# A change to a kernel

A Trainium2 kernel in raw Bass. Each change is traced through the code before it is run; then its result is given, and at the end why.

## The inputs

From the reference program:

~~~python
D_MODEL = 1024
BATCH = 1
SEQ = 2048
DEPTH = 1
DEC_BATCH = 8
DEC_SEQ = 4
PAST_LEN = 512
PAGE_SIZE = 128
H_A = 4
DH_A = 64
DV_A = 2 * DH_A
W_A = H_A * DV_A
H_B = 8
DH_B = 64
W_B = H_B * DH_B
Q_BLOCK = 128
EPS = 1e-6
NEG_INF = -1e30
FORGET_BIAS = 3.0
_SIZES = (2 * H_A * DH_A, 2 * H_A * DH_A, W_A, W_A, W_B, W_B, W_B, H_B, W_B, D_MODEL, D_MODEL)
D_IN = sum(_SIZES)
kernel_name = 'diff_fox_gated_hybrid_step'
_drawn_inputs = setup_inputs
def setup_inputs(seed: int = 0) -> dict:
    key = jax.random.key(seed)
    ks = jax.random.split(key, 32)
    n_pages = PAST_LEN // PAGE_SIZE
    n_used = DEC_BATCH * n_pages
    n_pool = n_used + (n_used + 3) // 4
    def nrm(k, shape, s=1.0):
        return s * jax.random.normal(k, shape, jnp.float32)
    return {
        'x_prompt': nrm(ks[0], (BATCH, SEQ, D_MODEL)),
        'x_sample': nrm(ks[1], (DEC_BATCH, DEC_SEQ, D_MODEL)),
        'cache_a_k': nrm(ks[2], (DEPTH, n_pool, PAGE_SIZE, 2, H_A, DH_A)),
        'cache_a_v': nrm(ks[3], (DEPTH, n_pool, PAGE_SIZE, H_A, DV_A)),
        'cache_b_k': nrm(ks[4], (DEPTH, n_pool, PAGE_SIZE, H_B, DH_B)),
        'cache_b_v': nrm(ks[5], (DEPTH, n_pool, PAGE_SIZE, H_B, DH_B)),
        'cache_b_logf': jax.nn.log_sigmoid(FORGET_BIAS + nrm(ks[6], (DEPTH, n_pool, PAGE_SIZE, H_B))),
        'page_table': jax.random.permutation(ks[7], n_pool)[:n_used].reshape(DEC_BATCH, n_pages).astype(jnp.int32),
        'c_prompt': nrm(ks[8], (BATCH, D_MODEL)),
        'c_sample': nrm(ks[9], (DEC_BATCH, D_MODEL)),
        'w_ada': nrm(ks[10], (DEPTH, D_MODEL, 3 * D_MODEL), D_MODEL ** -0.5),
        'b_ada': nrm(ks[11], (DEPTH, 3 * D_MODEL), 0.1),
        'w_in': nrm(ks[12], (DEPTH, D_MODEL, D_IN), D_MODEL ** -0.5),
        'b_f': FORGET_BIAS + nrm(ks[13], (DEPTH, H_B), 0.5),
        'g_q_a': 1.0 + nrm(ks[14], (DEPTH, DH_A), 0.02),
        'g_k_a': 1.0 + nrm(ks[15], (DEPTH, DH_A), 0.02),
        'g_q_b': 1.0 + nrm(ks[16], (DEPTH, DH_B), 0.02),
        'g_k_b': 1.0 + nrm(ks[17], (DEPTH, DH_B), 0.02),
        'lambda_q1': nrm(ks[18], (DEPTH, DH_A), 0.1),
        'lambda_k1': nrm(ks[19], (DEPTH, DH_A), 0.1),
        'lambda_q2': nrm(ks[20], (DEPTH, DH_A), 0.1),
        'lambda_k2': nrm(ks[21], (DEPTH, DH_A), 0.1),
        'g_sub_a': 1.0 + nrm(ks[22], (DEPTH, DV_A), 0.02),
        'w_out_a': nrm(ks[23], (DEPTH, W_A, D_MODEL), W_A ** -0.5),
        'w_out_b': nrm(ks[24], (DEPTH, W_B, D_MODEL), W_B ** -0.5),
        'w_o': nrm(ks[25], (DEPTH, D_MODEL, D_MODEL), D_MODEL ** -0.5),
    }
def setup_inputs(seed=0):
    import zlib
    import numpy as np
    out = dict(_drawn_inputs(seed))
    spreads = {}
    factors = {'cache_b_logf': 4.401,
     'g_q_a': 8.0,
     'g_k_a': 3.031,
     'g_q_b': 8.0,
     'g_k_b': 2.83,
     'lambda_q2': 5.886,
     'lambda_k2': 4.073,
     'g_sub_a': 8.0}
    for name, (base, spread) in spreads.items():
        noise = np.random.default_rng([zlib.crc32(name.encode()), seed]).standard_normal(out[name].shape)
        drawn = base * np.exp(spread * noise) if base else spread * noise
        out[name] = __import__('jax').numpy.asarray(drawn.astype(out[name].dtype))
    for name, factor in factors.items():
        out[name] = (out[name] * factor).astype(out[name].dtype)
    return out
~~~

## The kernel

This version passes the check below. Parts that the changes do not touch are left out, as marked.

~~~python
from contextlib import ExitStack
import numpy as np
import concourse.bass as bass
from concourse import mybir
P = 128
F32 = mybir.dt.float32
F32R = mybir.dt.float32r
BF16 = mybir.dt.bfloat16
I32 = mybir.dt.int32
ALU = mybir.AluOpType
ACT = mybir.ActivationFunctionType
AX = mybir.AxisListType
ds = bass.ds
# ... lines 14 to 16 left out
NB, NT = 8, 4
SR = NB * NT
HA, HB, DH, DVA = 4, 8, 64, 128
W = 512
NPG, PG = 4, 128
# ... lines 22 to 24 left out
GROUP = 4
# ... lines 26 to 36 left out
    def __init__(self, sem, base=0):
        self.sem, self.base, self.n = sem, base, 0
# ... lines 39 to 79 left out
    def sb(name, shape, dt=F32):
        return ctx.enter_context(nc.sbuf_tensor(f"{tag}_{name}", shape, dt))
    def ps(name, shape, dt=F32):
        return ctx.enter_context(nc.psum_tensor(f"{tag}_{name}", shape, dt))
    def sem(name):
        k.sems.append(nc.alloc_semaphore(f"{tag}_{name}"))
        return k.sems[-1]
# ... lines 87 to 97 left out
    def dram(name, shape, dt=F32):
# ... lines 99 to 112 left out
    k.pages = sb("pages", [1, NB * NPG], I32)
    k.lf = sb("lf", [P, NPG, NB, HB])
    k.ident = sb("ident", [P, P])
    k.ident_b = sb("ident_b", [P, P], BF16)
    k.mask_k = sb("mask_k", [P, P], BF16)
    k.mask_q = sb("mask_q", [P, P], BF16)
# ... lines 119 to 132 left out
def head(k):
    nc, t = k.nc, k.t
    RING, NG, NC = 3, HALF // GROUP, NB + 1
# ... lines 136 to 142 left out
    N = NG * KD
    with ExitStack() as ctx:
        sb, ps, sem = tools(k, ctx, "head")
# ... lines 146 to 170 left out
        ss_done, mean_done, rstd_done, xn_done, turned, hf_done, hi_act, hi_dve, lo_done = (
# ... lines 172 to 175 left out
        with nc.Block() as block:
# ... lines 177 to 204 left out
            def _(pool):
# ... lines 206 to 210 left out
                g.affine_select(out=k.ident[:], in_=k.ident[:], compare_op=ALU.not_equal, fill=1.0,
                                base=0, pattern=[[-1, P]], channel_multiplier=1).then_inc(made, 1)
# ... lines 213 to 220 left out
                g.affine_select(out=k.ident_b[:], in_=k.ident_b[:], compare_op=ALU.not_equal, fill=1.0,
                                base=0, pattern=[[-1, P]], channel_multiplier=1)
                g.affine_select(out=k.mask_k[:], in_=k.mask_k[:], compare_op=ALU.is_ge, fill=NEG,
                                base=0, pattern=[[-1, P]], channel_multiplier=1)
                g.affine_select(out=k.mask_q[:], in_=k.mask_q[:], compare_op=ALU.is_ge, fill=NEG,
                                base=0, pattern=[[1, P]], channel_multiplier=-1)
# ... lines 227 to 232 left out
            def _(act):
                a = nc.scalar
                for n, name in enumerate(("lambda_q1", "lambda_k1", "lambda_q2", "lambda_k2")):
                    act.dma_start(lam_in[:, n, :], t[name].to_broadcast([P, DH])).then_inc(lam_loaded, 16)
# ... lines 237 to 240 left out
                for j in range(6):
                    tile = bias[SR * j:SR * j + NC, :] if j < 4 else gate_bias[SR * (j - 4):SR * (j - 4) + NC, :]
                    act.dma_start(tile, t["b_ada"][0:1, CB * j:CB * j + CB].to_broadcast([NC, CB])).then_inc(bias_loaded, 16)
# ... lines 244 to 256 left out
                for n in range(N):
# ... lines 258 to 263 left out
                    if on_act(n):
                        a.activation(k.h_hi[:, kt, g * CB:(g + 1) * CB], ps_t[:, n % 4, :], ACT.Identity, scale=sc, bias=sh).then_inc(hi_act, 1)
            @block.vector
            def _(dve):
# ... lines 268 to 278 left out
                for g in range(NG):
                    dve.wait_ge(ss_done, (g + 1) * GROUP)
                    v.tensor_scalar(rstd[:, g, :], ss[:, g, :], 1.0 / D, EPS, ALU.mult, ALU.add).then_inc(mean_done, 1)
# ... lines 282 to 286 left out
                v.tensor_scalar(rstd_s, ss_s, 1.0 / D, EPS, ALU.mult, ALU.add).then_inc(mean_done, 1)
# ... lines 288 to 298 left out
                v.tensor_scalar(bias[2 * SR:P, :], bias[2 * SR:P, :], 1.0, None, ALU.add).then_inc(one_added, 1)
                dve.wait_ge(one_added, 1)
                dve.wait_ge(w_used, KD)
                v.tensor_tensor(ada[:], acc[:], bias[:], ALU.add).then_inc(ada_done, 1)
                dve.wait_ge(ada_turned, 1)
                blocks = [(out, 4 * h, small[:].rearrange("p (i c) -> p i c", i=4)[:, :, groups[2 * o + h]])
# ... lines 305 to 308 left out
                for n in range(N):
# ... lines 310 to 312 left out
                    if on_act(n):
                        dve.wait_ge(hi_act, act_high(n))
                    else:
                        v.tensor_copy(hi, hf[:, n % 3, :]).then_inc(hi_dve, 1)
                        dve.wait_ge(hi_dve, dve_high(n))
                    v.tensor_tensor(k.h_lo[:, kt, g * CB:(g + 1) * CB], hf[:, n % 3, :], hi.bitcast(F32), ALU.subtract).then_inc(lo_done, 1)
                dve.wait_ge(gate_used, KD)
                v.tensor_tensor(gate[:], acc[0:2 * SR, :], gate_bias[:], ALU.add).then_inc(gate_done, 1)
# ... lines 321 to 377 left out
    sb, _, sem = tools(k, ctx, "side")
    m = Store()
    m.tile = tile
    m.at = sample_views(m.tile)
# ... lines 382 to 387 left out
        sem(n) for n in ("pool_step", "dve_step", "listed", "made", "spread", "done", "filled", "rows_made", "stored"))
# ... lines 389 to 406 left out
        last = v.tensor_scalar(m.bits[:, n:n + 1], m.row[:, 0:1], bits, None, ALU.bitwise_and)
# ... lines 408 to 410 left out
        last = v.tensor_scalar(out, m.bits[0:R4, n:n + 1], scale, None, ALU.mult)
# ... lines 412 to 418 left out
        last = v.tensor_scalar(m.pos_t[:, h, :], m.column[:], SLOPES[h] / 2, None, ALU.mult)
# ... lines 420 to 430 left out
    g, at, step = k.nc.gpsimd, m.at, Tally(m.pool_step)
    def select(ap, pattern, cm, base, fill, op=ALU.is_ge):
        step.inc(g.affine_select(out=ap, in_=ap, compare_op=op, fill=fill, base=base, pattern=pattern, channel_multiplier=cm))
        step.wait(pool)
    pool.wait_ge(m.stored, 2 * POS * 16)
    g.iota(at.past.bitcast(I32), pattern=[[1, PAST]], base=-PAST, channel_multiplier=0)
# ... lines 437 to 458 left out
    v, at, step = k.nc.vector, m.at, m.step
# ... lines 460 to 464 left out
        last = v.tensor_scalar(m.bits[:, n:n + 1], m.row[:, 0:1], bits, None, ALU.bitwise_and)
# ... lines 466 to 468 left out
        last = v.tensor_scalar(out, m.bits[:, n:n + 1], scale, None, ALU.mult)
# ... lines 470 to 495 left out
        last = v.tensor_copy(at.sel[:, c, :, :], m.match[:, c, :].unsqueeze(1).to_broadcast([P, NB, SR]))
    last.then_inc(m.spread, 1)
def side_ended(k, m, pool):
    g, at, step = k.nc.gpsimd, m.at, Tally(m.done)
    pool.wait_ge(m.spread, 1)
    pattern = [[-1, NB], [1, NB], [0, NT]]
    for ap, fill in ((at.new, NEG), (at.sel[:, 0, :, :], 0.0), (at.sel[:, 1, :, :], 0.0)):
        ap = ap.rearrange("p b k -> p (b k)")
        step.inc(g.affine_select(out=ap, in_=ap, compare_op=ALU.is_equal, fill=fill, base=0, pattern=pattern, channel_multiplier=0))
# ... lines 505 to 507 left out
def later_rows(k, ctx, ps):
    sb, _, sem = tools(k, ctx, "later")
# ... lines 510 to 518 left out
    (e.raw_loaded, e.ss_done, e.mean_done, e.rstd_done, e.xn_done, e.turned, e.hf_done, e.hi_act, e.hi_dve, e.lo_done) = (
        sem(n) for n in ("raw_loaded", "ss_done", "mean_done", "rstd_done", "xn_done", "turned", "hf_done", "hi_act",
# ... lines 521 to 530 left out
    for kt, rows in enumerate(weight_rows(k, C_VA)):
# ... lines 532 to 538 left out
def later_mean(k, e, dve, g):
    dve.wait_ge(e.ss_done, GROUP * (g + 1))
    k.nc.vector.tensor_scalar(e.rstd[:, g, :], e.ss[:, g, :], 1.0 / D, EPS, ALU.mult, ALU.add).then_inc(e.mean_done, 1)
# ... lines 542 to 547 left out
        last = k.nc.vector.tensor_scalar(e.x[g][:, j, :], e.x[g][:, j, :], e.rstd[:, g, j:j + 1], None, ALU.mult)
    last.then_inc(e.xn_done, 1)
def later_turn(k, e, pe, n):
    g, kt = n // KD, n % KD
    if kt == 0:
        pe.wait_ge(e.xn_done, g + 1)
    if n >= 2:
        pe.wait_ge(e.hf_done, n - 1)
        if later_on_act(n - 2):
            pe.wait_ge(e.hi_act, later_act_high(n - 2))
    for j in range(GROUP):
        last = k.nc.tensor.transpose(e.ps[:, n % 2, j * P:(j + 1) * P], e.x[g][:, j, kt * P:(kt + 1) * P], k.ident[:])
    last.then_inc(e.turned, 1)
def later_high(k, e, act, n):
    g, kt = n // KD, n % KD
# ... lines 563 to 568 left out
    if later_on_act(n):
        k.nc.scalar.activation(k.h_hi[:, kt, cols], src, ACT.Identity, scale=sc, bias=sh).then_inc(e.hi_act, 1)
def later_low(k, e, dve, n):
    g, kt = n // KD, n % KD
# ... lines 573 to 575 left out
    if later_on_act(n):
        dve.wait_ge(e.hi_act, later_act_high(n))
    else:
        k.nc.vector.tensor_copy(hi, e.hf[:, n % 2, :]).then_inc(e.hi_dve, 1)
        dve.wait_ge(e.hi_dve, later_dve_high(n))
# ... lines 581 to 587 left out
    for kt in kts:
# ... lines 589 to 598 left out
    sb, _, sem = tools(k, ctx, "forget")
# ... lines 600 to 611 left out
def forget_constants(k, f, pool):
# ... lines 613 to 616 left out
    g.affine_select(out=f.tri[:], in_=f.tri[:], compare_op=ALU.is_ge, fill=0.0, base=0, pattern=[[1, P]], channel_multiplier=-1)
    g.iota(f.pos[:], pattern=[[P, TILES]], base=0, channel_multiplier=1).then_inc(f.made, 1)
def forget_add(k, f, dve):
    dve.wait_ge(f.loaded, 16)
    k.nc.vector.tensor_tensor(f.x[:], k.logf[:], f.b_f[:].unsqueeze(1).to_broadcast([P, TILES + 1, HB]), ALU.add).then_inc(f.x_done, 1)
# ... lines 622 to 652 left out
        last = v.tensor_tensor_scan(f.incl[:, h, :], f.ones[:, 0:TILES], total[:, h, :], 0.0, ALU.mult, ALU.add)
# ... lines 654 to 664 left out
        last = k.nc.tensor.transpose(ps[:, (2 + g) * P:(3 + g) * P], flat[:, g * P:(g + 1) * P], k.ident[:])
    last.then_inc(f.turned, 1)
def forget_rows_high(k, f, act, ps):
    act.wait_ge(f.turned, 1)
    k.nc.scalar.activation(f.rows[HI][:], ps[:, 2 * P:4 * P].rearrange("p (g c) -> p g c", g=2), ACT.Copy).then_inc(f.hi_done, 1)
def forget_rows_low(k, f, dve, ps):
    dve.wait_ge(f.hi_done, 1)
# ... lines 672 to 682 left out
def project(k, half):
# ... lines 684 to 717 left out
    with ExitStack() as ctx:
        sb, ps, sem = tools(k, ctx, f"proj{half}")
# ... lines 720 to 757 left out
        with nc.Block() as block:
# ... lines 759 to 801 left out
            def _(sp):
# ... lines 803 to 806 left out
                for n, name in enumerate(g_names):
                    sp.dma_start(gains[:, n, :], t[name].to_broadcast([P, DH])).then_inc(g_loaded, 16)
# ... lines 809 to 828 left out
                for n, (c, j, kind, b) in enumerate(tiles):
# ... lines 830 to 846 left out
                    if half and n == 2:
                        sp.dma_start(bias.b_f[:], t["b_f"].to_broadcast([P, HB])).then_inc(bias.loaded, 16)
# ... lines 849 to 879 left out
            def _(act):
                act.sem_inc(z_read, R)
                def keep_w(c, par, at):
                    act.wait_ge(w_split, c * KD + KD)
                    for part in (HI, LO):
                        act.dma_start(k.w_split[at, part].rearrange("o p a n -> p o a n"),
                                      w_parts[part][par].unsqueeze(1).bitcast(F32)).then_inc(w_stored[par], 16)
# ... lines 887 to 953 left out
            def _(dve):
# ... lines 955 to 991 left out
                for n, (c, j, kind, b) in enumerate(tiles):
# ... lines 993 to 1013 left out
                    if kind in "qk":
                        step.inc(nc.vector.reduce_sum(ss[0:pn, :], si.rearrange("p (u d) -> p u d", d=DH), AX.X))
                        step.wait(dve)
                        nc.vector.tensor_scalar(rstd[0:pn, :], ss[0:pn, :], 1.0 / DH, EPS, ALU.mult, ALU.add).then_inc(mean_done, 1)
# ... lines 1018 to 1120 left out
    k.first_km, k.first_v = sb("km", [P, 2, SEQ]), sb("v", [P, 2, TILES, DVA])
# ... lines 1122 to 1124 left out
def att_buffers(k, ctx):
    _, _, sem = tools(k, ctx, "map")
# ... lines 1127 to 1129 left out
    a.qm = sb("qm", [P, 2, SEQ], F32R)
    a.k2 = [sb("k2_0", [P, 2, SEQ], F32R)]
    q2, qm, k2 = (x[:].rearrange("p m s -> p (m s)") for x in (a.q2, a.qm, a.k2[0]))
    a.km, a.v_hi, a.v_lo = [k.first_km[:]], [k.first_v[:, HI, :, :]], [k.first_v[:, LO, :, :]]
# ... lines 1134 to 1150 left out
def load_b(k, sp, u):
# ... lines 1152 to 1156 left out
    q2, k2, qm, km = both2[:, 0, :], both2[:, 1, :], bothm[:, 0, :], bothm[:, 1, :]
# ... lines 1158 to 1176 left out
def load_km(k, sp, h):
# ... lines 1178 to 1180 left out
    sp.dma_start(a.km[b][0:DH, :, :].bitcast(F32), unit(k.k_lo)).then_inc(a.k_in[b], 16)
def load_ones(k, sp, b):
    for m in range(2):
        sp.dma_start(k.att.km[b][DH:DH + 2, m, :].bitcast(F32), k.pick_rows[0:2]).then_inc(k.att.ones_in[b], 16)
# ... lines 1185 to 1190 left out
    sb, _, sem = tools(k, ctx, "gate")
# ... lines 1192 to 1200 left out
RING = 3
# ... lines 1202 to 1225 left out
def gates_and_maxima(k):
# ... lines 1227 to 1231 left out
    before = [0]
# ... lines 1233 to 1238 left out
    SLOTS = 3
# ... lines 1240 to 1244 left out
    due, at = [], START
# ... lines 1246 to 1255 left out
    with ExitStack() as ctx:
        sb, ps, sem = tools(k, ctx, "max")
# ... lines 1258 to 1264 left out
        s_ps = ps("s_ps", [P, SLOTS, 1024])
        stored = [sem(f"stored{i}") for i in range(R)]
        z_done, z_read = sem("z_done"), sem("z_read")
        s_done, max_done, sum_done, over_done, scaled, log_done, neg_done, turned, hi_done, lo_done, shift_stored = (
            sem(n) for n in ("s_done", "max_done", "sum_done", "over_done", "scaled", "log_done", "neg_done", "turned", "hi_done",
                             "lo_done", "shift_stored"))
        end_step = sem("end_step")
        with nc.Block() as block:
            @block.sync
            def _(sp):
# ... lines 1275 to 1281 left out
                for n, (c, j) in enumerate(tiles):
                    if n:
                        store(n - 1)
                    while ahead < len(loads):
# ... lines 1286 to 1289 left out
                        if free:
                            sp.wait_ge(s_done, free)
# ... lines 1292 to 1297 left out
                    if n == NZ - TAIL:
                        assert ahead == len(loads) and upto[n - 1] == NT_
                        sp.wait_ge(s_done, NT_)
# ... lines 1301 to 1307 left out
            def _(act):
# ... lines 1309 to 1328 left out
                for n in range(NZ):
# ... lines 1330 to 1345 left out
                    if n == NZ - TAIL + 1:
                        act.wait_ge(turned, 1)
                        nc.scalar.activation(rows[HI][:], s_ps[:, 0, 0:2 * P].rearrange("p (g c) -> p g c", g=2), ACT.Copy).then_inc(hi_done, 1)
# ... lines 1349 to 1358 left out
            def _(dve):
                def top(x):
                    i, u, qh, kh, qt = tasks[x]
                    dve.wait_ge(s_done, x + 1)
                    nc.vector.tensor_reduce(neg_top[:, kh, u, qt:qt + 1], s_ps[:, x % SLOTS, 0:width[x]], AX.X, ALU.max,
# ... lines 1364 to 1368 left out
                for n in range(NZ):
# ... lines 1370 to 1378 left out
                    if n == NZ - TAIL:
# ... lines 1380 to 1393 left out
                        nc.vector.tensor_tensor(sums[:, 0, :, late], sums[:, 0, :, late], sums[:, 1, :, late], ALU.add).then_inc(over_done, 1)
                        dve.wait_ge(log_done, 1)
                        nc.vector.tensor_tensor(shift[:, 0:NA, :], shift[:, 0:NA, :], logs[:], ALU.subtract).then_inc(neg_done, 1)
                        dve.wait_ge(hi_done, 1)
                        nc.vector.tensor_tensor(rows[LO][:], s_ps[:, 0, 0:2 * P].rearrange("p (g c) -> p g c", g=2),
# ... lines 1399 to 1401 left out
            def _(pe):
                def score(x):
# ... lines 1404 to 1415 left out
                    q2, qm = a.max_q2[:, at:at + P], a.max_qm[:, at:at + P]
                    for c0 in range(0, width[x], 512):
                        w = min(512, width[x] - c0)
                        diag = qh == kh and c0 + w == width[x]
                        o = s_ps[:, x % SLOTS, c0:c0 + w]
                        k2 = a.max_k2[:, key % RING * 1024 + c0:key % RING * 1024 + c0 + w]
                        km = a.max_km[key % RING][:, c0:c0 + w]
                        if u < NA:
                            nc.tensor.matmul(o, q2, k2, start=True, stop=False)
                            last = nc.tensor.matmul(o, qm[0:AQ], km[0:AQ], start=False, stop=not diag)
                        else:
                            last = nc.tensor.matmul(o, qm[0:AB], km[0:AB], start=True, stop=not diag)
                        if diag:
                            last = nc.tensor.matmul(s_ps[:, x % SLOTS, width[x] - P:width[x]], k.ident_b[:], k.mask_k[:], start=False, stop=True)
                    last.then_inc(s_done, 1)
                x = 0
                h_parts = [k.h_hi, k.h_lo]
                for n, (c, j) in enumerate(tiles):
# ... lines 1434 to 1436 left out
                    if n == NZ - TAIL + 1:
                        pe.wait_ge(neg_done, 1)
                        flat = shift[:].rearrange("p u t -> p (u t)")
                        for g in range(2):
                            last = nc.tensor.transpose(s_ps[:, 0, g * P:(g + 1) * P], flat[:, g * P:(g + 1) * P], k.ident[:])
# ... lines 1442 to 1448 left out
                    if j < HALF:
                        terms = three_terms(range(KD))
                        product = (nc.tensor.matmul(zn, h_parts[hp][:, kt, rows_j], right(wp, kt), start=m == 0, stop=m == 3 * KD - 1)
                                   for m, ((hp, kt), (wp, _)) in enumerate(terms))
# ... lines 1453 to 1460 left out
def attention_a(k):
# ... lines 1462 to 1464 left out
    NGR = TILES // GROUP
    steps = [(h, g, kt) for h in range(HA) for g in range(NGR) for kt in (*range(4 * g, 4 * g + 4), *range(4 * g))]
    N, NH = len(steps), len(steps) // HA
    AHEAD, PR, CR, HR, LATE = 3, 4, 3, 4, 2
    PLACES = 3
    ends = [n for n in range(N) if n + 1 == N or steps[n + 1][1] != steps[n][1]]
    group_of = lambda n: steps[n][0] * NGR + steps[n][1]
    width = lambda n: 512 - P * max(0, steps[n][2] - 4 * steps[n][1])
# ... lines 1473 to 1475 left out
    AUG = DH + 2
    with ExitStack() as ctx:
        sb, ps, sem = tools(k, ctx, "att_a")
        pf = sb("pf", [P, PR, 2, 512])
        pc = sb("pc", [P, CR, 512])
        p_hi, p_lo = sb("p_hi", [P, HR, 512], F32R), sb("p_lo", [P, HR, 512], F32R)
        o_t = sb("o_t", [P, 2, 512])
        o = sb("o", [P, 4, GROUP, dv])
        s_ps = ps("s_ps", [P, PLACES, 2, 512])
        acc = ps("acc", [P, 2, 512])
        pages_in, lf_in = sem("pages_in"), sem("lf_in")
        s_done, p_done, diff_done, hi_act, hi_dve, split_done, pv_done = (
            sem(n) for n in ("s_done", "p_done", "diff_done", "hi_act", "hi_dve", "split_done", "pv_done"))
        acc_read, turned_done, o_done = sem("acc_read"), sem("turned_done"), sem("o_done")
        stored = [sem(f"stored{i}") for i in range(4)]
        with nc.Block() as block:
            @block.sync
            def _(sp):
                def store(G):
                    h, g = G // NGR, G % NGR
                    sp.wait_ge(o_done, G + 1)
                    sp.dma_start(o_out[:, g * GROUP:(g + 1) * GROUP, h * dv:(h + 1) * dv], o[:, G % 4, :, :]).then_inc(stored[G % 4], 16)
# ... lines 1498 to 1501 left out
                for e in ends:
                    h, g, _ = steps[e]
                    G = group_of(e)
                    sp.wait_ge(s_done, e + 1)
# ... lines 1506 to 1509 left out
                    if g == NGR - 1 and h + 2 < HA:
                        sp.wait_ge(p_done, e + 1)
                        load_k2(k, sp, h + 2)
                        load_km(k, sp, h + 2)
                        sp.wait_ge(pv_done, e + 1)
                        load_v(k, sp, h + 2)
                    if g == NGR - 1 and h + 2 == HA:
                        sp.wait_ge(pv_done, e + 1)
                        load_b(k, sp, 0)
                store(HA * NGR - 1)
                for s in range(4):
                    sp.wait_ge(stored[s], 16 * HA * NGR // 4)
            @block.gpsimd
            def _(pool):
                cache_f = t["cache_b_logf"].rearrange("z n r h -> (z n) r h")
                pool.dma_start(k.pages[:], t["page_table"].rearrange("b n -> (b n)").unsqueeze(0)).then_inc(pages_in, 16)
                pool.wait_ge(pages_in, 16)
                with pool.Fori(0, NB) as b:
                    for g in range(NPG):
                        pg = pool.value_load(k.pages[0:1, ds(b * NPG + g, 1)], min_val=0, max_val=cache_f.shape[0] - 1)
                        pool.dma_start(k.lf[:, g, ds(b, 1), :], cache_f[ds(pg, 1)].rearrange("n r h -> r n h")).then_inc(lf_in, 16)
                pool.wait_ge(lf_in, 16 * NB * NPG)
            @block.scalar
            def _(act):
                def cast(n):
                    w = width(n)
                    act.wait_ge(diff_done, n + 1)
                    if n >= HR:
                        act.wait_ge(pv_done, n - HR + 1)
                    nc.scalar.activation(p_hi[:, n % HR, 0:w], pc[:, n % CR, 0:w], ACT.Copy).then_inc(hi_act, 1)
                def take(m):
                    G = group_of(m)
                    act.wait_ge(pv_done, m + 1)
# ... lines 1543 to 1545 left out
                for n, (h, g, kt) in enumerate(steps):
                    w = width(n)
                    col = 12 + kt - 4 * g
                    if n >= PR:
                        act.wait_ge(diff_done, n - PR + 1)
                    act.wait_ge(s_done, n + 1)
                    nc.scalar.activation(pf[:, n % PR, :, 0:w], s_ps[:, n % PLACES, :, 0:w], ACT.Exp,
                                         bias=a.bias[h % 2][:, col:col + 1]).then_inc(p_done, 1)
# ... lines 1554 to 1556 left out
                        take(n - LATE)
                if on_act(N - 1):
                    cast(N - 1)
                take(N - 1)
            @block.vector
            def _(dve):
                def difference(n):
                    w = width(n)
                    dve.wait_ge(p_done, n + 1)
                    if n >= CR:
                        dve.wait_ge(split_done, n - CR + 1)
                    nc.vector.scalar_tensor_tensor(pc[:, n % CR, 0:w], pf[:, n % PR, 1, 0:w], k.neg_lam[:], pf[:, n % PR, 0, 0:w],
                                                   ALU.mult, ALU.add).then_inc(diff_done, 1)
                def cast(n):
                    w = width(n)
                    dve.wait_ge(diff_done, n + 1)
                    if n >= HR:
                        dve.wait_ge(pv_done, n - HR + 1)
                    nc.vector.tensor_copy(p_hi[:, n % HR, 0:w], pc[:, n % CR, 0:w]).then_inc(hi_dve, 1)
                def low(n):
                    w = width(n)
                    if on_act(n):
                        dve.wait_ge(hi_act, act_casts(n))
                    else:
                        dve.wait_ge(hi_dve, dve_casts(n))
                    if n >= HR:
                        dve.wait_ge(pv_done, n - HR + 1)
                    nc.vector.tensor_tensor(p_lo[:, n % HR, 0:w], pc[:, n % CR, 0:w], p_hi[:, n % HR, 0:w].bitcast(F32),
                                            ALU.subtract).then_inc(split_done, 1)
# ... lines 1586 to 1591 left out
                for n in range(N):
# ... lines 1593 to 1599 left out
                low(N - 1)
                finish(N - 1)
            @block.tensor
            def _(pe):
                def scores(n):
                    h, g, kt = steps[n]
                    w = width(n)
                    qs, ks = slice((g + 1) * 512 - w, (g + 1) * 512), slice(kt * P, (kt + 1) * P)
                    if n % NH == 0:
                        pe.wait_ge(a.k_in[h % 2], 64 * (h // 2 + 1))
                        pe.wait_ge(a.ones_in[h % 2], 32)
                    if kt == 4 * g:
                        pe.wait_ge(a.q_in[g], 64 * (h + 1))
                    if n >= PLACES:
                        pe.wait_ge(p_done, n - PLACES + 1)
                    for m in range(2):
                        out = s_ps[:, n % PLACES, m, 0:w]
                        nc.tensor.matmul(out, a.k2[h % 2][:, m, ks], a.q2[:, m, qs], start=True, stop=False)
                        last = nc.tensor.matmul(out, a.km[h % 2][0:AUG, m, ks], a.qm[0:AUG, m, qs], start=False, stop=kt < 4 * g)
                        if kt >= 4 * g:
                            last = nc.tensor.matmul(s_ps[:, n % PLACES, m, 0:P], k.ident_b[:], k.mask_q[:], start=False, stop=True)
                    last.then_inc(s_done, 1)
                def turn(m):
                    G = group_of(m)
                    pe.wait_ge(acc_read, G + 1)
                    for j in range(GROUP):
                        last = nc.tensor.transpose(acc[:, G % 2, j * P:(j + 1) * P], o_t[:, G % 2, j * P:(j + 1) * P], k.ident[:])
                    last.then_inc(turned_done, 1)
                for n in range(AHEAD):
                    scores(n)
                for n, (h, g, kt) in enumerate(steps):
                    if n + AHEAD < N:
                        scores(n + AHEAD)
# ... lines 1633 to 1636 left out
                    pe.wait_ge(split_done, n + 1)
# ... lines 1638 to 1643 left out
                    nc.tensor.matmul(out, a.v_hi[h % 2][:, kt, :], hi, start=kt == 4 * g, stop=False, skip_group_check=True)
                    nc.tensor.matmul(out, a.v_lo[h % 2][:, kt, :], hi, start=False, stop=False, skip_group_check=True)
                    last = nc.tensor.matmul(out, a.v_hi[h % 2][:, kt, :], lo, start=False, stop=n in ends, skip_group_check=True)
                    last.then_inc(pv_done, 1)
                turn(N - 1)
def attention_b(k):
# ... lines 1650 to 1652 left out
    NGR = TILES // GROUP
    steps = [(u, g, kt) for u in range(HB) for g in range(NGR) for kt in (4 * g, 4 * g + 2, *range(0, 4 * g, 2))]
    N, NS = len(steps), len(steps) // HB
    AHEAD, PLACES, PR, HR, LATE, OR = 2, 3, 4, 4, 1, 8
    AUG = DH + 4
    tile_width = lambda g, kt: 512 - P * max(0, kt - 4 * g)
    width = lambda n: sum(tile_width(steps[n][1], steps[n][2] + j) for j in range(2))
    ends = [n for n in range(N) if n + 1 == N or steps[n + 1][1] != steps[n][1]]
    group_of = lambda n: steps[n][0] * NGR + steps[n][1]
    with ExitStack() as ctx:
        sb, ps, sem = tools(k, ctx, "att_b")
        ones = sb("ones", [P, TILES, DH])
        pf = sb("pf", [P, PR, 1024])
        p_hi, p_lo = sb("p_hi", [P, HR, 1024], F32R), sb("p_lo", [P, HR, 1024], F32R)
        o_t = sb("o_t", [P, 2, 512])
        recip = sb("recip", [P, 2, GROUP])
        o = sb("o", [P, OR, GROUP, dv])
        s_ps = ps("s_ps", [P, PLACES, 1024])
        acc = ps("acc", [P, 2, 512])
        ones_made, ones_done, s_done, p_done, hi_done, split_done, pv_done = (
            sem(n) for n in ("ones_made", "ones_done", "s_done", "p_done", "hi_done", "split_done", "pv_done"))
        acc_read, turned_done, recip_done, o_done = (sem(n) for n in ("acc_read", "turned_done", "recip_done", "o_done"))
        stored = [sem(f"stored{i}") for i in range(OR)]
        with nc.Block() as block:
            @block.sync
            def _(sp):
                def store(G):
                    u, g = G // NGR, G % NGR
                    sp.wait_ge(o_done, G + 1)
                    sp.dma_start(o_out[:, g * GROUP:(g + 1) * GROUP, u * dv:(u + 1) * dv], o[:, G % OR, :, :]).then_inc(stored[G % OR], 16)
                load_b(k, sp, 1)
                sp.dma_start(a.b_places[1][1][DH:DH + 2, 1, :].bitcast(F32), k.pick_rows[0:2]).then_inc(a.ones_in[1], 16)
                for e in ends:
# ... lines 1686 to 1688 left out
                    if G % NGR == NGR - 1 and steps[e][0] + 2 < HB:
                        sp.wait_ge(pv_done, e + 1)
                        load_b(k, sp, steps[e][0] + 2)
                    if G % NGR == NGR - 1 and steps[e][0] + 3 == HB:
# ... lines 1693 to 1698 left out
            def _(pool):
                nc.gpsimd.memset(ones[:], 1.0).then_inc(ones_made, 1)
            @block.scalar
            def _(act):
                def take(m):
                    G = group_of(m)
                    act.wait_ge(pv_done, m + 1)
                    if G >= 2:
                        act.wait_ge(turned_done, G - 1)
                    nc.scalar.activation(o_t[:, G % 2, :], acc[:, G % 2, :], ACT.Copy).then_inc(acc_read, 1)
                act.wait_ge(ones_made, 1)
                for n in range(N):
                    if n % NS == 0 and steps[n][0] < 2:
                        s = steps[n][0]
                        nc.scalar.activation(a.v_hi[s][:, :, dv:P], ones[:], ACT.Copy).then_inc(ones_done, 1)
                    w = width(n)
                    act.wait_ge(s_done, n + 1)
                    if n >= PR:
                        act.wait_ge(split_done, n - PR + 1)
                    nc.scalar.activation(pf[:, n % PR, 0:w], s_ps[:, n % PLACES, 0:w], ACT.Exp).then_inc(p_done, 1)
                    if n - LATE in ends:
                        take(n - LATE)
                take(N - 1)
            @block.vector
            def _(dve):
                def cast(n):
                    w = width(n)
                    dve.wait_ge(p_done, n + 1)
                    if n >= HR:
                        dve.wait_ge(pv_done, n - HR + 1)
                    nc.vector.tensor_copy(p_hi[:, n % HR, 0:w], pf[:, n % PR, 0:w]).then_inc(hi_done, 1)
                def low(n):
                    w = width(n)
                    dve.wait_ge(hi_done, n + 1)
                    nc.vector.tensor_tensor(p_lo[:, n % HR, 0:w], pf[:, n % PR, 0:w], p_hi[:, n % HR, 0:w].bitcast(F32),
                                            ALU.subtract).then_inc(split_done, 1)
                def finish(m):
                    G = group_of(m)
                    view = acc[:, G % 2, :].rearrange("p (j c) -> p j c", j=GROUP)
                    dve.wait_ge(turned_done, G + 1)
                    nc.vector.reciprocal(recip[:, G % 2, :], view[:, :, dv]).then_inc(recip_done, 1)
                    dve.wait_ge(recip_done, G + 1)
                    if G >= OR:
                        dve.wait_ge(stored[G % OR], 16 * (G // OR))
                    nc.vector.tensor_tensor(o[:, G % OR, :, :], view[:, :, 0:dv],
                                            recip[:, G % 2, :].unsqueeze(2).to_broadcast([P, GROUP, dv]), ALU.mult).then_inc(o_done, 1)
                for n in range(N):
                    cast(n)
                    low(n)
                    if n - LATE - 1 in ends:
                        finish(n - LATE - 1)
                finish(N - 1)
            @block.tensor
            def _(pe):
                def scores(n):
                    u, g, kt = steps[n]
                    s = u % 2
                    both2, bothm = a.b_places[s]
                    q2, k2, qm, km = both2[:, 0, :], both2[:, 1, :], bothm[0:AUG, 0, :], bothm[0:AUG, 1, :]
# ... lines 1758 to 1761 left out
                    if n >= PLACES:
                        pe.wait_ge(p_done, n - PLACES + 1)
                    at = 0
                    for j in range(2):
                        w = tile_width(g, kt + j)
                        qs, ks = slice((g + 1) * 512 - w, (g + 1) * 512), slice((kt + j) * P, (kt + j + 1) * P)
                        out = s_ps[:, n % PLACES, at:at + w]
                        nc.tensor.matmul(out, k2[:, ks], q2[:, qs], start=True, stop=False, skip_group_check=True)
                        last = nc.tensor.matmul(out, km[:, ks], qm[:, qs], start=False, stop=kt < 4 * g, skip_group_check=True)
                        if kt >= 4 * g:
                            last = nc.tensor.matmul(s_ps[:, n % PLACES, at:at + P], k.ident_b[:], k.mask_q[:], start=False, stop=True,
                                                    skip_group_check=True)
                        at += w
                    last.then_inc(s_done, 1)
                def turn(m):
                    G = group_of(m)
                    pe.wait_ge(acc_read, G + 1)
                    for j in range(GROUP):
                        last = nc.tensor.transpose(acc[:, G % 2, j * P:(j + 1) * P], o_t[:, G % 2, j * P:(j + 1) * P], k.ident[:])
                    last.then_inc(turned_done, 1)
                for n in range(AHEAD):
                    scores(n)
                for n, (u, g, kt) in enumerate(steps):
                    if n + AHEAD < N:
                        scores(n + AHEAD)
# ... lines 1787 to 1789 left out
                    if n % NS == 0:
                        pe.wait_ge(a.b_v_in[s], 32 * (u // 2 + 1))
                        if u < 2:
                            pe.wait_ge(ones_done, u + 1)
                    pe.wait_ge(split_done, n + 1)
# ... lines 1795 to 1797 left out
                    for j in range(2):
                        w = tile_width(g, kt + j)
                        hi, lo = p_hi[:, n % HR, at:at + w], p_lo[:, n % HR, at:at + w]
                        out = acc[:, G % 2, 512 - w:512]
                        nc.tensor.matmul(out, a.v_hi[s][:, kt + j, :], hi, start=kt + j == 4 * g, stop=False, skip_group_check=True)
                        nc.tensor.matmul(out, a.v_hi[s][:, kt + j, :], lo, start=False, stop=False, skip_group_check=True)
                        last = nc.tensor.matmul(acc[0:dv, G % 2, 512 - w:512], a.v_lo[s][:, kt + j, 0:dv], hi, start=False, stop=False,
                                                skip_group_check=True)
                        at += w
                    last.then_inc(pv_done, 1)
                turn(N - 1)
SMP = {}
for _name, _cols in (("own", W), ("past", PAST), ("new", NB * SR), ("sel", 2 * NB * SR), ("pick_f", NB * 2 * SR), ("pick_h", 2 * SR),
# ... lines 1811 to 1813 left out
def sample_views(tile):
    at = {n: tile[:, a:b] for n, (a, b) in SMP.items()}
    m = Store()
    m.own, m.past, m.order, m.tri = at["own"], at["past"], at["order"], at["tri"][0:SR, :]
    m.new = at["new"].rearrange("p (b k) -> p b k", b=NB)
    m.sel = at["sel"].rearrange("p (c b k) -> p c b k", c=2, b=NB)
    m.pick_f = at["pick_f"].rearrange("p (b e r) -> p b e r", b=NB, e=2)
# ... lines 1821 to 1823 left out
def out_weights(k, ctx):
    nc, t = k.nc, k.t
    _, _, sem = tools(k, ctx, "wo")
# ... lines 1827 to 1830 left out
    w.loaded, w.hi_done, w.lo_done = [sem("loaded0"), sem("loaded1")], [sem("hi0"), sem("hi1")], [sem("lo0"), sem("lo1")]
    k.out_w = w
def load_out_w(k, sp, i, s):
    w = k.out_w
    sp.dma_start(w.raw[:, s:s + 1, :], w.src[s][:, ds(i, 1), :]).then_inc(w.loaded[s], 16)
def out_w_high(k, act, i, s):
    w = k.out_w
    act.wait_ge(w.loaded[s], i * 16 + 16)
    k.nc.scalar.activation(w.parts[HI][:, s:s + 1, ds(i, 1), :], w.raw[:, s:s + 1, :].unsqueeze(2), ACT.Copy).then_inc(w.hi_done[s], 1)
def out_w_low(k, dve, i, s):
    w = k.out_w
    dve.wait_ge(w.hi_done[s], i + 1)
    k.nc.vector.tensor_tensor(w.parts[LO][:, s:s + 1, ds(i, 1), :], w.raw[:, s:s + 1, :].unsqueeze(2),
                              w.parts[HI][:, s:s + 1, ds(i, 1), :].bitcast(F32), ALU.subtract).then_inc(w.lo_done[s], 1)
CACHES = (("cache_a_k", "m h d"), ("cache_b_k", "h d"), ("cache_a_v", "h d"), ("cache_b_v", "h d"))
def page_buffers(k, ctx):
    c = Store()
    c.kv = [[ctx.enter_context(k.nc.sbuf_tensor(f"smp_{n}0", [P, NPG, W], F32)) for n in ("k_a", "k_b", "v_a", "v_b")]]
# ... lines 1849 to 1851 left out
def load_pages(k, sp, b, s, what):
    c = k.cache
    pages = [sp.value_load(k.pages[0:1, ds(b * NPG + g, 1)], min_val=0, max_val=c.src[0].shape[0] - 1) for g in range(NPG)]
    for n in (2 * what, 2 * what + 1):
        for g in range(NPG):
            sp.dma_start(c.kv[s][n][:, g:g + 1, :], c.src[n][ds(pages[g], 1)].rearrange("n r c -> r n c")).then_inc(c.kv_in[s][n], 16)
def merge_buffers(k, ctx):
    _, _, sem = tools(k, ctx, "mrg")
    sb = lambda name, shape, dt=F32: ctx.enter_context(k.nc.sbuf_tensor(f"mrg_{name}", shape, dt, side="right"))
# ... lines 1861 to 1870 left out
def merge_rows(tile, pn, ap):
    return ap[ds(tile * P, P)] if pn == P else ap[SEQ:SEQ + SR]
def merge_load(k, sp, tile, pn):
    m = k.merging
    for n, src in enumerate((k.o_a, k.o_b)):
# ... lines 1876 to 1889 left out
def merge_gates(k, dve, n, pn):
# ... lines 1891 to 1896 left out
    v.tensor_scalar(m.ms[0:pn, :], m.ms[0:pn, :], 1.0 / DVA, EPS, ALU.mult, ALU.add).then_inc(m.S["mean_done"], 1)
# ... lines 1898 to 1900 left out
    step.inc(v.tensor_tensor(heads(m.gates[0:pn, 0:W]), heads(m.gates[0:pn, 0:W]),
                             m.gain[0:pn, :].unsqueeze(1).to_broadcast([pn, HA, DVA]), ALU.mult))
# ... lines 1903 to 1909 left out
        last = k.nc.vector.scalar_tensor_tensor(m.u[0:pn, c], m.ob[0:pn, c], m.rstd[0:pn, h:h + 1], m.gates[0:pn, c], ALU.mult, ALU.mult)
# ... lines 1911 to 1913 left out
        at = (c % 4) * P
        last = k.nc.tensor.transpose(ps_t[:, c // 4, at:at + pn], src[0:pn, c * P:(c + 1) * P], k.ident[0:pn, 0:pn])
# ... lines 1916 to 1918 left out
        last = k.nc.scalar.activation(hi[:, 4 * c:4 * c + 4, 0:pn], ps_t[:, c, :].rearrange("p (a r) -> p a r", a=4)[:, :, 0:pn], ACT.Copy)
# ... lines 1920 to 1922 left out
        last = k.nc.vector.tensor_tensor(parts[LO][:, 4 * c:4 * c + 4, 0:pn], ps_t[:, c, :].rearrange("p (a r) -> p a r", a=4)[:, :, 0:pn],
                                         parts[HI][:, 4 * c:4 * c + 4, 0:pn].bitcast(F32), ALU.subtract)
    return last
def sample(k):
    nc, t = k.nc, k.t
    KEYS = PAST + SR
    TURNS = NB // 2
    GROUPS = [(e, c, slice(SR * (2 * e + c), SR * (2 * e + c) + SR)) for e in range(2) for c in range(2)]
    with ExitStack() as ctx:
        sb, ps, sem = tools(k, ctx, "smp")
        k.cache.kv.append([sb(f"{n}1", [P, NPG, W]) for n in ("k_a", "k_b", "v_a", "v_b")])
        kv = k.cache.kv
        const = sb("const", [P, NSMP])
        at = sample_views(const)
# ... lines 1937 to 1961 left out
        with nc.Block() as block:
            @block.sync
            def _(sp):
# ... lines 1965 to 1968 left out
                def next_v(b, s, i):
                    sp.wait_ge(S["filled"], 1)
                    sp.wait_ge(S["pv_done"], b - 1)
# ... lines 1972 to 1987 left out
                sp.wait_ge(S["turned"], (NB - 1) * 8)
                sp.dma_start(k.merging.gain[:], t["g_sub_a"].to_broadcast([P, DVA])).then_inc(k.merging.S["gain_in"], 16)
# ... lines 1990 to 2011 left out
            def _(dve):
# ... lines 2013 to 2017 left out
                def prepare(b, s):
# ... lines 2019 to 2022 left out
                    v.tensor_copy(pick_b[s][:].unsqueeze(1), at.pick_f[:, ds(b, 1), :, :]).then_inc(S["prepared"], 1)
                def choose(b, s):
                    v.tensor_copy(sel_b[s][:].unsqueeze(2), at.sel[:, :, ds(b, 1), :]).then_inc(S["chosen"], 1)
# ... lines 2026 to 2029 left out
                def biased(b):
                    dve.wait_ge(S["s_done"], b + 1)
                    v.tensor_tensor(sc[:, 0:PAST], ps_s[:], at.past, ALU.add)
                    v.tensor_tensor(sc[:, PAST:KEYS].unsqueeze(1), ps_n.unsqueeze(1), at.new[:, ds(b, 1), :], ALU.add).then_inc(S["max_done"], 1)
                    dve.wait_ge(S["max_done"], b * 2 + 1)
                    v.tensor_reduce(neg_max[:], sc[:], AX.X, ALU.max, negate=True).then_inc(S["max_done"], 1)
                def turning(b, s, first):
                    dve.wait_ge(S["p_done"], b + 1)
# ... lines 2038 to 2042 left out
                def turned(b, first):
                    dve.wait_ge(S["pt_ready"], b + 1)
                    if not first:
                        dve.wait_ge(S["pv_done"], b)
                    v.tensor_copy(pT[:].rearrange("p g c r -> p (g c r)"), ps_p[:, 0:NPG * 2 * SR])
                    v.tensor_copy(pT_new[0:SR, :, :].rearrange("p c r -> p (c r)"), ps_p[0:SR, NPG * 2 * SR:]).then_inc(S["pt_copied"], 1)
                def own_columns(b, first=False):
                    dve.wait_ge(S["pv_done"], b + 1)
# ... lines 2051 to 2058 left out
                v.tensor_scalar(f_rel[0:NB * HB, :], f_past, f_past[:, PAST - 1:PAST], None, ALU.subtract).then_inc(S["f_ready"], 1)
# ... lines 2060 to 2064 left out
                def body(i, s, first, last):
                    b = i * 2 + s
                    if not first:
                        if not last:
                            dve.wait_ge(S["s_done"], b)
# ... lines 2070 to 2093 left out
                dve.wait_ge(S["picked"], NB)
# ... lines 2095 to 2098 left out
            def _(act):
# ... lines 2100 to 2104 left out
                def probabilities(b, first=False):
# ... lines 2106 to 2109 left out
                    a.activation(pr[:], sc[:], ACT.Exp, bias=neg_max[:], accum_out=sums[:]).then_inc(S["p_done"], 1)
# ... lines 2111 to 2126 left out
            def _(pe):
                mm, tr = nc.tensor.matmul, nc.tensor.transpose
                def turn_k(i, s, first=0, end=8):
                    b = i * 2 + s
                    for n in range(first, end):
                        c, p = n // 4, n % 4
                        if p == 0:
                            pe.wait_ge(kv_in[s][c], i * (16 * NPG) + 16 * NPG)
# ... lines 2135 to 2139 left out
                def scores(i, s):
# ... lines 2141 to 2154 left out
                    last.then_inc(S["s_done"], 1)
# ... lines 2156 to 2170 left out
                def turn_p(b):
# ... lines 2172 to 2174 left out
                    mm(ps_p[0:SR, NPG * 2 * SR:], pr[:, PAST:KEYS], turn[:], start=True, stop=True).then_inc(S["pt_ready"], 1)
                def body(i, s, first, last):
# ... lines 2177 to 2193 left out
                    for c in range(2):
                        pe.wait_ge(kv_in[s][2 + c], i * (16 * NPG) + 16 * NPG)
# ... lines 2196 to 2200 left out
                    done.then_inc(S["pv_done"], 1)
# ... lines 2202 to 2205 left out
def merge(k):
# ... lines 2207 to 2209 left out
    with ExitStack() as ctx:
        sb, ps, sem = tools(k, ctx, "mrg")
# ... lines 2212 to 2228 left out
        with nc.Block() as block:
            @block.sync
            def _(sp):
# ... lines 2232 to 2249 left out
                sp.dma_start(res[:], k.ada_gate[SR:SR + 1, :].to_broadcast([P, D])).then_inc(S["res_in"], 16)
# ... lines 2251 to 2314 left out
            def _(dve):
# ... lines 2316 to 2320 left out
                def low(n, pn, hi_done, parts, done):
                    dve.wait_ge(hi_done, n + 1)
                    turned_rows_low(k, ps_t, pn, parts).then_inc(done, 1)
                def combine(n, pn, first):
# ... lines 2325 to 2331 left out
                    v.tensor_tensor(y[0:pn, :], y[0:pn, :], y2[0:pn, :], ALU.add).then_inc(S["y_done"], 1)
                def finish(n, pn):
# ... lines 2334 to 2339 left out
                    v.tensor_tensor(out[0:pn, :], out[0:pn, :], x[0:pn, :], ALU.add).then_inc(S["out_done"], 1)
# ... lines 2341 to 2422 left out
    for name, shape in OUTPUTS:
# ... lines 2424 to 2438 left out
~~~

## The check

Each version is built for the chip and then run in the instruction-level simulator with its race detector on. The run must end, and the outputs must be finite and agree with the reference within bounds. A version can fail by a data race, a semaphore race, a deadlock, NaN or inf, wrong values, a read of memory that it has not written, or a refusal by the build. The simulator fills memory that was never written with NaN and refuses most reads of bytes that still belong to an earlier tile. The race detector takes semaphore waits and drains, with what follows from them, as order. Queue order serves between TensorE's matmuls and transposes, except in the row-tile case below; on another engine it does not order a compute instruction's write after an earlier compute instruction's read, whatever the distance. It also counts as data races, when nothing orders them, two engines on one PSUM bank and 32-partition quadrant, reads included; two matmuls from different row tiles of one tiling mode into one bank and quadrant; and two Pool instructions in which different Q7 cores both read or both write the same 16 partitions, the cores being counted from each operand's start partition. A wait on an engine's compute instruction covers its earlier compute instructions. Most reads of SBUF or PSUM bytes last written under another tensor's name are refused, padding included.

## Change 1, to the kernel above

~~~diff
--- before.py
+++ after.py
@@ -1484,8 +1484,10 @@
         s_ps = ps("s_ps", [P, PLACES, 2, 512])
         acc = ps("acc", [P, 2, 512])
         pages_in, lf_in = sem("pages_in"), sem("lf_in")
-        s_done, p_done, diff_done, hi_act, hi_dve, split_done, pv_done = (
-            sem(n) for n in ("s_done", "p_done", "diff_done", "hi_act", "hi_dve", "split_done", "pv_done"))
+        s_done, p_done, causal, diff_done, hi_act, hi_dve, split_done, pv_done = (
+            sem(n) for n in ("s_done", "p_done", "causal", "diff_done", "hi_act", "hi_dve", "split_done", "pv_done"))
+        diagonal = [n for n in range(N) if steps[n][2] >= 4 * steps[n][1]]
+        causal_before = {n: i + 1 for i, n in enumerate(diagonal)}
         acc_read, turned_done, o_done = sem("acc_read"), sem("turned_done"), sem("o_done")
         stored = [sem(f"stored{i}") for i in range(4)]
         with nc.Block() as block:
@@ -1523,11 +1525,17 @@
             def _(pool):
                 cache_f = t["cache_b_logf"].rearrange("z n r h -> (z n) r h")
                 pool.dma_start(k.pages[:], t["page_table"].rearrange("b n -> (b n)").unsqueeze(0)).then_inc(pages_in, 16)
-                pool.wait_ge(pages_in, 16)
-                with pool.Fori(0, NB) as b:
-                    for g in range(NPG):
-                        pg = pool.value_load(k.pages[0:1, ds(b * NPG + g, 1)], min_val=0, max_val=cache_f.shape[0] - 1)
-                        pool.dma_start(k.lf[:, g, ds(b, 1), :], cache_f[ds(pg, 1)].rearrange("n r h -> r n h")).then_inc(lf_in, 16)
+                for i, n in enumerate(diagonal):
+                    pool.wait_ge(p_done, n + 1)
+                    blocks = pf[:, n % PR, :, 0:P]
+                    nc.gpsimd.affine_select(out=blocks, in_=blocks, compare_op=ALU.is_ge, fill=0.0, base=0,
+                                            pattern=[[0, 2], [1, P]], channel_multiplier=-1).then_inc(causal, 1)
+                    b = i // GROUP - 1
+                    if i % GROUP == GROUP - 1 and 0 <= b < NB:
+                        pool.wait_ge(pages_in, 16)
+                        for g in range(NPG):
+                            pg = pool.value_load(k.pages[0:1, b * NPG + g:b * NPG + g + 1], min_val=0, max_val=cache_f.shape[0] - 1)
+                            pool.dma_start(k.lf[:, g, b:b + 1, :], cache_f[ds(pg, 1)].rearrange("n r h -> r n h")).then_inc(lf_in, 16)
                 pool.wait_ge(lf_in, 16 * NB * NPG)
             @block.scalar
             def _(act):
@@ -1563,6 +1571,8 @@
                 def difference(n):
                     w = width(n)
                     dve.wait_ge(p_done, n + 1)
+                    if n in causal_before:
+                        dve.wait_ge(causal, causal_before[n])
                     if n >= CR:
                         dve.wait_ge(split_done, n - CR + 1)
                     nc.vector.scalar_tensor_tensor(pc[:, n % CR, 0:w], pf[:, n % PR, 1, 0:w], k.neg_lam[:], pf[:, n % PR, 0, 0:w],
@@ -1615,9 +1625,7 @@
                     for m in range(2):
                         out = s_ps[:, n % PLACES, m, 0:w]
                         nc.tensor.matmul(out, a.k2[h % 2][:, m, ks], a.q2[:, m, qs], start=True, stop=False)
-                        last = nc.tensor.matmul(out, a.km[h % 2][0:AUG, m, ks], a.qm[0:AUG, m, qs], start=False, stop=kt < 4 * g)
-                        if kt >= 4 * g:
-                            last = nc.tensor.matmul(s_ps[:, n % PLACES, m, 0:P], k.ident_b[:], k.mask_q[:], start=False, stop=True)
+                        last = nc.tensor.matmul(out, a.km[h % 2][0:AUG, m, ks], a.qm[0:AUG, m, qs], start=False, stop=True)
                     last.then_inc(s_done, 1)
                 def turn(m):
                     G = group_of(m)
~~~

### Trace

1. The hunks in order.
   - Semaphores: `causal` is allocated. Python lists `diagonal` and `causal_before` are built from `steps`.
   - Pool block: the `Fori` gather of `k.lf` is replaced by an unrolled loop over `diagonal`. It waits on `p_done`, runs an in-place `affine_select` on `pf[:, n % PR, :, 0:P]`, and increments `causal`. Page loads of batch `b` are interleaved.
   - Vector `difference`: a wait on `causal` is added for diagonal steps.
   - Tensor `scores`: the `k.ident_b` by `k.mask_q` matmul into `s_ps[..., 0:P]` is removed, and the `km`/`qm` matmul always has `stop=True`.

2. Do the counts agree? `NGR` = 2048/128/4 = 4, and each head has 4 diagonal steps per group, so 16 per head and 64 in all. Head 0 has 4 + 8 + 12 + 16 = 40 steps, so N = 160. `diagonal` begins 0, 1, 2, 3 (group 0), then 4, 5, 6, 7 (group 1, kt 4..7), then 12..15 (group 2) and 24..27 (group 3). `causal_before[0]` = 1, `causal_before[12]` = 9, and the last diagonal, n = 120 + 27 = 147, maps to 64. Pool issues 64 increments in that order, so each wait is met by its own select and those before it.

3. Is the right region cleared? `s_ps` has key on the partition and query on the free axis, since the stationary operand is `a.k2[..., ks]`. For diagonal steps `qs` starts at (g+1)*512 - w, with w = 512 - 128*(kt - 4g). At g = 1, kt = 6 that gives w = 256 and qs from 768 = 6*128, which is the key tile's own start. So columns 0:P are the triangular block. The select's value is query column minus partition, kept where it is at least 0. `mask_q` was made with the same pattern `[[1, P]]` and multiplier -1, filling NEG elsewhere. The extra `[0, 2]` dimension repeats it over both maps. At kt = 4g + 3, w = 128, so all 128 columns were written by the Exp. The geometry matches.

4. Can the select race on `pf`? Scalar writes slot n % 4 and increments `p_done`; Pool waits for n + 1. Vector waits for `causal` before reading both maps. Scalar's next write of the slot, step n + 4, waits `diff_done` >= n + 1, which follows the `causal` wait. For slot 0, diagonal n = 0 and then n = 4: Pool's second select waits `p_done` >= 5, which follows `diff_done` >= 1, which follows `causal` >= 1. That orders same-slot Pool accesses too. Neighbouring selects use different slots, and input and output start on the same partition, so each Q7 core serves the same 16 partitions. This is closed by the added wait and the old `diff_done` wait.

5. Is the select legal on Pool? `pf` is an SBUF fp32 tensor, not PSUM, and earlier code uses `affine_select` on Pool over fp32. Shape [128, 2, 128] against two pattern dimensions is consistent.

6. Are all batches gathered, and is there a cycle? The load fires at i % 4 == 3 with b = i // 4 - 1: i = 3 gives -1 and is skipped, i = 7 gives b = 0, i = 35 gives b = 7, and i = 39 gives 8, which is skipped. So 8 batches of 4 pages, 32 DMAs, total 512, meet the final wait of 16*8*4. `pages_in` reaches 16 from a DMA issued first. Each select precedes the DMAs of its turn, and no wait inside the loop needs a later step: `p_done` n + 1 needs `diff_done` n - 3, whose select is already issued. No cycle appears. The 32 unrolled `value_load` calls use more registers than a loop body of 4 if none is released; the builder's register handling is not printed, so this remains a small risk.

7. Does removing the mask matmul break a PSUM group? `k2`/`q2` has `start=True`, and the following `km`/`qm` matmul covers the same w columns with `stop=True`. `s_done` is still attached to `last`. `k.mask_q` and `k.ident_b` remain used in `attention_b`. Fine.

8. What values does Exp now see? Before, future keys had NEG added and gave 0. Now Exp is taken over the raw triangle and only afterwards replaced. The row shift comes from `gates_and_maxima`, whose `top` reduces `s_ps` after `k.mask_k` has been added on diagonal tiles; so the shift bounds only keys at or before the query. Does anything bound future keys? No printed line does.

9. Size of the excess. q is rms-normalised over 64 elements with gain near 8, and k with gain near 3.03. Norms are about 64 and 24, the dot product's standard deviation about 64*24/8 = 194, and after the usual 1/8 scale (the scaling line is left out) about 24. Query 0 has one allowed key, score about 24*z; its 127 future keys reach about +2.6*24 = 62. An excess over 88.7 overflows fp32 and needs an own score under about -26, roughly one in seven for each of 8 head-map pairs; rows 1, 2 and 3 add chances. The positional bias, by key through `a.bias`, also grows toward later keys with `SLOPES[h]`, whose values are left out, and raises the excess for a steep head. So inf in `pf` is likely for at least one row.

10. Does that inf survive? A select takes the fill rather than multiplying, so masked positions become 0.0 before Vector reads them; the subtraction `pf0 + neg_lam*pf1` never sees them. The final outputs would then be finite and right. But the check lists inf on the way as a failure, and the Exp instruction itself writes inf to `pf` before the select runs. The Trainium skill's ScalarE page says inputs are saturated or special-cased by per-function tables; it gives no finite cap for Exp.

11. Weighing. Ordering, counts and geometry hold. The doubtful place is Exp on unmasked future scores, data-determined and met at the first group of some head. If intermediate inf is counted, the run stops there; if it is not, the version should pass, since the riskiest new access, the in-place write of `pf`, is closed by `dve.wait_ge(causal, causal_before[n])`. The forecast is inf on the way, with a pass as the main alternative.

Verdict before the run: it produces NaN or inf (chance of passing: 36 in 100).

### Result

The version produced NaN or inf.

~~~text
NonfiniteError: dt.float32@att_a_s_ps_set:[[3072, 128], [1, 1024]]_acted has 2 nonfinite elements, 0.00152587890625%
~~~

## Trying a fix

Steps 8 to 10 found it. The message names the Exp of `s_ps`: 3072 is the partition pitch, 1024 is both maps at w = 512, and 2 of 131072 elements are 0.00152587890625 percent. Repair: the Pool select must precede Exp and fill `NEG`.

~~~diff
--- before.py
+++ after.py
@@ -1487,4 +1487,5 @@
         s_done, p_done, causal, diff_done, hi_act, hi_dve, split_done, pv_done = (
             sem(n) for n in ("s_done", "p_done", "causal", "diff_done", "hi_act", "hi_dve", "split_done", "pv_done"))
+        staged = sem("staged")
         diagonal = [n for n in range(N) if steps[n][2] >= 4 * steps[n][1]]
         causal_before = {n: i + 1 for i, n in enumerate(diagonal)}
@@ -1527,7 +1528,7 @@
                 pool.dma_start(k.pages[:], t["page_table"].rearrange("b n -> (b n)").unsqueeze(0)).then_inc(pages_in, 16)
                 for i, n in enumerate(diagonal):
-                    pool.wait_ge(p_done, n + 1)
+                    pool.wait_ge(staged, i + 1)
                     blocks = pf[:, n % PR, :, 0:P]
-                    nc.gpsimd.affine_select(out=blocks, in_=blocks, compare_op=ALU.is_ge, fill=0.0, base=0,
+                    nc.gpsimd.affine_select(out=blocks, in_=blocks, compare_op=ALU.is_ge, fill=NEG, base=0,
                                             pattern=[[0, 2], [1, P]], channel_multiplier=-1).then_inc(causal, 1)
                     b = i // GROUP - 1
@@ -1558,6 +1559,15 @@
                         act.wait_ge(diff_done, n - PR + 1)
                     act.wait_ge(s_done, n + 1)
-                    nc.scalar.activation(pf[:, n % PR, :, 0:w], s_ps[:, n % PLACES, :, 0:w], ACT.Exp,
-                                         bias=a.bias[h % 2][:, col:col + 1]).then_inc(p_done, 1)
+                    exp_bias = a.bias[h % 2][:, col:col + 1]
+                    if n in causal_before:
+                        blocks = pf[:, n % PR, :, 0:P]
+                        nc.scalar.activation(blocks, s_ps[:, n % PLACES, :, 0:P], ACT.Copy).then_inc(staged, 1)
+                        act.wait_ge(causal, causal_before[n])
+                        last = nc.scalar.activation(blocks, blocks, ACT.Exp, bias=exp_bias)
+                        if w > P:
+                            last = nc.scalar.activation(pf[:, n % PR, :, P:w], s_ps[:, n % PLACES, :, P:w], ACT.Exp, bias=exp_bias)
+                    else:
+                        last = nc.scalar.activation(pf[:, n % PR, :, 0:w], s_ps[:, n % PLACES, :, 0:w], ACT.Exp, bias=exp_bias)
+                    last.then_inc(p_done, 1)
                     if n >= 1 and on_act(n - 1):
                         cast(n - 1)
~~~

Exp now sees future keys only as `NEG`, so they give zero, as with the mask matmul. `staged` orders the Copy before the select and `causal` the select before the in-place Exp; `p_done` on the last activation covers both Exps. Pool waits only for copies already reachable, so no cycle appears. Small risks are one more semaphore, the left-out value of `NEG`, and the select's two-dimension pattern, which the failing run may not have reached. Chance of passing: 87 in 100.

The patched version passed the check.

The run confirms that selecting with `NEG` before Exp passes the check; it was not run on a chip. The patch cures the fault and keeps the mask matmul out. It gives up the overlap of Pool's select with Scalar: at all 64 diagonal steps Scalar now adds a Copy and waits for `causal`. The Vector wait on `causal` is redundant, since `p_done` already follows it. That masked entries come out as zero rests on the left-out value of `NEG`.

## Why change 1 failed

The rule comes from the message: the result of the Exp must be finite, whatever later overwrites it. Before the change the `k.ident_b[:]`, `k.mask_q[:]` matmul added the mask to the future scores in `s_ps` before `ACT.Exp` read them. The row shift never protected them, for it bounds only allowed keys.

On a chip (not run) the code has Pool replace those entries before `difference` reads them, and allowed keys stay bounded, so likely only the checker objects.

The trace in hindsight. The forecast was right, and by the real cause: step 8 decided it, and step 9 sized it. One figure is loose in step 9: "64*24/8 = 194" is 192; 194 needs the unrounded k norm 24.25. The estimate of about 24 after scaling stands.

Step 9 rested on the left-out 1/8 scaling line and on unseen `SLOPES` and `a.bias`. Step 10 guessed that the select discards inf; no printed line states it, and the patched version does not test it, since its select sees finite scores. Step 10 also says that the check lists inf on the way as a failure; the printed text says only "NaN or inf" and does not say where. Step 11 left this open, and the result shows that an intermediate inf counts. Step 1 calls `causal_before` a list; it is a dict, which changes nothing.

The result settles step 11's main doubt, and step 6's register doubt, since the version was built and reached the simulator. The orderings in step 4 were not shown clean for the whole run, because it stopped early; the patched version ran to the end, but with its select ordered by `staged` and before Exp.

To carry over. When a causal mask moves from before an Exp to after it, check whether the subtracted maximum covers the masked keys too; if it covers only allowed keys, bound the excess, from the gains and any bias that Exp adds, against about 88.7.
